# A change to a kernel

A Trainium2 kernel in raw Bass. Each change is traced through the code before it is run; then its result is given, and at the end why.

## The inputs

From the reference program:

~~~python
D_MODEL = 2048
BATCH = 1
SEQ = 256
DEPTH = 1
GRID_W = 64
CTX_LEN = 256
EPS = 1e-6
CONV_DIM = D_MODEL // 2
CONV_WIDTH = 31
SGU_DIM = D_MODEL // 2
SGU_CHUNK = 128
SGU_GROUPS = SGU_DIM // 128
NA_HEAD_DIM = 64
NA_HEADS = (D_MODEL // 2) // NA_HEAD_DIM
NA_DIM = NA_HEADS * NA_HEAD_DIM
NA_KH = 8
NA_KW = 16
N_BRANCH = 3
D_FF = 4 * D_MODEL
Q_OFF = 2 * CONV_DIM + 2 * SGU_DIM
K_OFF = Q_OFF + NA_DIM
V_OFF = K_OFF + NA_DIM
G_OFF = V_OFF + NA_DIM
IN_DIM = G_OFF + N_BRANCH * D_MODEL
NEG_INF = -1e30
DEPTH_2 = 2
DSW_HEADS = 8
DSW_HEAD_DIM = D_MODEL // 16
DSW_WIDTH = DSW_HEADS * DSW_HEAD_DIM
DSW_PATTERNS = ((128, 1), (512, 4), (2048, 16))
DSW_BLOCK = 128
GLA_HEADS = 4
GLA_DK = D_MODEL // 16
GLA_DV = D_MODEL // 8
GLA_QK_WIDTH = GLA_HEADS * GLA_DK
GLA_WIDTH = GLA_HEADS * GLA_DV
GLA_RANK = 16
GLA_TAU = 16.0
S5_WIDTH = D_MODEL // 2
S5_GROUP = 16
S5_GROUPS = S5_WIDTH // S5_GROUP
S5_STATE = 64
S5_DT_MIN = 1e-3
S5_DT_MAX = 1e-1
HGRN_HEADS = 8
CHUNK = 64
def setup_inputs(seed=0):
    out = dict(first_inputs(seed))
    for name, value in second_inputs(seed + 1).items():
        if name != "x":
            out[name + "_2"] = value
    return out
def setup_inputs(seed=0):
    import zlib
    import numpy as np
    out = dict(_drawn_inputs(seed))
    spreads = {}
    factors = {'b_in': 5.337,
     'conv_b': 8.0,
     'conv_ln_g': 3.045,
     'conv_ln_b': 8.0,
     'sgu_ln_b': 8.0,
     'na_rpb': 3.451,
     'b_o': 4.946,
     'b_ff1': 3.814,
     'b_ff2': 4.899,
     's5_b_glu_2': 3.553,
     'sgu_ln_g': 3.409}
    for name, (base, spread) in spreads.items():
        noise = np.random.default_rng([zlib.crc32(name.encode()), seed]).standard_normal(out[name].shape)
        drawn = base * np.exp(spread * noise) if base else spread * noise
        out[name] = jnp.asarray(drawn.astype(out[name].dtype))
    for name, factor in factors.items():
        out[name] = (out[name] * factor).astype(out[name].dtype)
    return out
~~~

## The kernel

This version passes the check below. Parts that the changes do not touch are left out, as marked.

~~~python
from contextlib import ExitStack, contextmanager
import numpy as np
import concourse.bass as bass
import concourse.mybir as mybir
F32 = mybir.dt.float32
I32 = mybir.dt.int32
ACT = mybir.ActivationFunctionType
ALU = mybir.AluOpType
AX_X = mybir.AxisListType.X
ds = bass.ds
P = 128
D = 2048
KT = D // P
HW = D // 2
HT = HW // P
T = 256
# ... lines 17 to 21 left out
GRID = 64
WIN = 16
NHEAD = 16
# ... lines 25 to 27 left out
LEVELS = 8
TWO_PI = 6.283185307179586
ROUND = 12582912.0
A1, A2, SU, SV, WQ, WK, WV, WG = 0, 1024, 2048, 3072, 4096, 5120, 6144, 7168
PACKS = (
    (("b_in", 104), ("norm1_g", 16), ("conv_b", 8)),
# ... lines 34 to 39 left out
COL = {}
# ... lines 41 to 45 left out
STREAM = (
    ("a2", "w_in", A2, 2, 16, 128), ("a1", "w_in", A1, 2, 16, 128),
    ("su", "w_in", SU, 2, 16, 128), ("sv", "w_in", SV, 2, 16, 128),
    ("q", "w_in", WQ, 2, 16, 128), ("k", "w_in", WK, 2, 16, 128), ("v", "w_in", WV, 2, 4, 512),
# ... lines 50 to 71 left out
assert len(CHUNK_AT) == 64
# ... lines 73 to 76 left out
    def __init__(self, sem, step=1):
        self.sem, self.step, self.n, self.round, self.per = sem, step, 0, None, 0
    def up(self):
        self.n += 1
        return self.step
    def now(self, more=0):
        n = (self.n + more) * self.step
        return n if self.round is None else self.round * (self.per * self.step) + n
    def next(self):
        self.n += 1
        return self.now()
@contextmanager
def rounds(eng, n, per):
# ... lines 90 to 94 left out
    for c, k in per.items():
        assert c.n - start[c] == k, (c.sem, c.n - start[c], k)
        c.round, c.n = None, start[c] + n * k
def program(nc, dram, out):
    ctx = ExitStack()
    with ctx:
        def sb(name, shape, dt=F32):
            return ctx.enter_context(nc.sbuf_tensor(name, shape, dt))
        ring = sb("ring", [P, 4, 2048])
        arena = sb("arena", [P, 41984])
        cols = sb("cols", [P, len(PACKS) * P])
# ... lines 106 to 112 stand in the diff
        gain = sb("gain", [P, 3, KT])
        taps = sb("taps", [P, HT, 32])
        bq = sb("bq", [P, HT])
        small = sb("small", [P, 16])
        s5p = sb("s5p", [P, 12, 32])
        psum = ctx.enter_context(nc.psum_tensor("psum", [P, 8, 512], F32))
# ... lines 119 to 134 left out
        WMASK = at(41840, GRID)
# ... lines 136 to 140 left out
        NQ, NK = at(12288, HT, T), at(14336, HT, 2 * T)
        ATT = NQ
# ... lines 143 to 145 left out
        BIAS = at(34032, NHEAD, 6, GRID)
# ... lines 147 to 158 left out
        LC, LMASK = at(32256, 2, T), at(32768, LEVELS, P)
# ... lines 160 to 170 left out
        QA, KA = at(10240, HT, T), at(12288, HT, T)
# ... lines 172 to 179 left out
        GLA = {"K": KB, "Q": QB, "V": VB, "D": GG, "F": at(24576, 1024), "A": at(23552, LEVELS, P),
# ... lines 181 to 194 left out
        HG = {"K": KH, "Q": QD, "V": ID, "D": FD, "F": at(8192, 1024), "A": at(38912, LEVELS, P),
# ... lines 196 to 199 left out
        def sem(name):
            if name not in sems:
                sems[name] = ctx.enter_context(nc.semaphore(name))
            return sems[name]
        class Counts(dict):
            def __missing__(self, name):
                self[name] = Count(sem(name), 16 if name.startswith("load") else 1)
                return self[name]
# ... lines 208 to 213 stand in the diff
            shape[axis] = n
            return a.broadcast_to(shape)
        def full(c, b):
            return f"bank{b}_full_for_{c}"
        def free(c, b):
            return f"bank{b}_read_by_{c}"
# ... lines 220 to 250 left out
        def _(pe):
# ... lines 252 to 292 left out
            def beside(name, x, c, side, N=T, mid=None):
                for q in range(4 * ROUNDS[name]):
                    one_slot(name, tiles_of(x), c, q % 4, N, mid=None if mid is None else (lambda q=q: mid(q)))
                    side(q)
# ... lines 297 to 309 left out
            def turn(pieces, b, c):
                take(b, c)
                for k, (piece, off) in enumerate(pieces):
                    r, m = piece.shape[0], piece.shape[1]
                    mm = pe.transpose(psum[0:m, b, off:off + r], piece, ident[0:r, 0:r])
                mm.then_inc(sem(full(c, b)), n[full(c, b)].up())
            def sum_rows(src, b, c, tiles):
                take(b, c)
                for k in range(tiles):
                    mm = pe.matmul(psum[:, b, 0:T], ones[:, :], src[:, k, :], start=(k == 0), stop=(k == tiles - 1))
# ... lines 320 to 333 left out
                b = 2 + j % 2
                take(b, "dve")
                for m in range(4):
                    mm = pe.matmul(psum[:, b, 2 * m:2 * m + 2], MODROW[:, j % 2, m * P:(m + 1) * P], pick[:, :],
                                   start=True, stop=True)
                mm.then_inc(sem(full("dve", b)), n[full("dve", b)].up())
# ... lines 340 to 346 stand in the diff
            n["load_packs"].n = sum(len(p) for p in PACKS)
            pe.wait_ge(sem("load_packs"), n["load_packs"].now())
            for j in range(5):
                rows = sum(r for _, r in PACKS[j])
                turn([(PACK[j][0:rows, :], 0)], 4 + j % 2, "dve")
            pe.wait_ge(sem("pick_ready"), n["pick_ready"].next())
# ... lines 353 to 379 left out
            def alone(q):
# ... lines 381 to 392 left out
            def beside_k(q):
# ... lines 394 to 405 left out
                elif q == 4:
                    n["sgu_turned"].n += 6
                    pe.wait_ge(sem("sgu_turned"), n["sgu_turned"].now())
                    for g in range(HT):
                        b = 4 + g % 2
                        take(b, "dve")
                        for t in range(2):
                            o = psum[:, b, t * P:(t + 1) * P]
                            pe.matmul(o, VT[:, t, g * P:(g + 1) * P], WST[:, g, :], start=True, stop=False)
                            mm = pe.matmul(o, ident[0:HT, g:g + 1].broadcast_to([HT, P]), SGB[0:HT, :], start=False,
# ... lines 416 to 423 left out
            beside("a2", HL, "act", alone)
            beside("a1", HL, "dve", beside_a1)
            beside("su", HL, "act", beside_su)
            beside("sv", HL, "act", alone)
            beside("q", HL, "act", alone)
# ... lines 429 to 441 left out
                            if s == k == 3:
                                mm.then_inc(sem(full("act", 4 * half + t)), n[full("act", 4 * half + t)].up())
                    if half == 0 and s == 1:
                        mod_sums(7)
                    elif half == 1 and s == 2:
                        mod_sums(0)
# ... lines 448 to 463 stand in the diff
                    pe.wait_ge(sem("probs_ready"), n["probs_ready"].next())
                    turn([(PR[:, p % 2, h, k * P:(k + 1) * P], k * P) for k in range(4)], 6 + h, "act")
            def values(p):
                i, b = p // 2, p % 2
                for h in range(2):
                    pe.wait_ge(sem(free("act", 6 + h)), n[full("act", 6 + h)].now(1))
# ... lines 470 to 476 left out
            def beside_gates(base):
                def side(q):
                    t = base + q - 4
# ... lines 480 to 495 left out
            beside("out_att", ATT, "dve", beside_gates(64))
            pe.wait_ge(sem("mixed"), n["mixed"].next())
            stationary("o", MIX, "dve")
            def rms(sq, tiles):
                pe.wait_ge(sem("squares_ready"), n["squares_ready"].next())
                sum_rows(sq, 4, "dve", tiles)
# ... lines 502 to 541 left out
            def level_scores(f, h, b):
                o = (h % 4) * T
                for half in range(2):
                    take(4 + half, "dve")
                    for l in range(4 * half, 4 * half + 4):
                        r = slice(b * P, (b + 1) * P)
# ... lines 548 to 577 left out
                                       sq[:, (h0 + h) * each + e, :], start=(e == 0), stop=(e == each - 1))
                    if h % 2 == 1:
                        mm.then_inc(sem(full("dve", b)), n[full("dve", b)].up())
            def dil_scores(i):
                if i < 3:
                    pe.wait_ge(sem(free("act", i)), n[full("act", i)].now(0 if i == 2 else 1))
# ... lines 584 to 597 stand in the diff
                turn([(DP[:, i % 2, k * P:(k + 1) * P], k * P) for k in range(3)], 6, "act")
            def dil_values(i):
                pe.wait_ge(sem(free("act", 6)), n[full("act", 6)].now(1))
                take(7, "dve")
                v = [VA[:, t, i * P:(i + 1) * P] for t in range(2)]
                pe.matmul(psum[:, 7, 0:P], v[0], PTD[:, 0:P], start=True, stop=True)
# ... lines 604 to 606 left out
            def beside_ab(base):
                def side(q):
                    t = base + q
# ... lines 610 to 644 left out
            beside_tokens("vb", H2, "act", alone)
# ... lines 646 to 656 left out
            def s5_inputs(ut):
# ... lines 658 to 660 left out
                for j in range(4):
                    r = slice(32 * j, 32 * j + 32)
# ... lines 663 to 667 left out
            def s5_outputs(half):
                pe.wait_ge(sem("states_ready"), n["states_ready"].next())
                for q in range(4):
# ... lines 671 to 673 left out
                    for j in range(4):
                        r = slice(32 * j, 32 * j + 32)
# ... lines 676 to 727 left out
        def _(act):
            n = Counts()
            A = act.activation
# ... lines 731 to 739 left out
            def beside(name, fn, side):
                for q in range(4 * ROUNDS[name]):
                    s = q % 4
                    act.wait_ge(sem(full("act", s)), n[full("act", s)].next())
                    fn(q // 4, s).then_inc(sem(free("act", s)), n[free("act", s)].up())
                    side(q)
            def one(t, k):
                return t[:, ds(k, 1), :].rearrange("p a t -> p (a t)")
# ... lines 748 to 763 left out
            for q in range(2):
                A(cvec[:, :, q], craw[:, q, :], ACT.Silu).then_inc(sem("scalar_step"), n["scalar_step"].up())
                act.wait_ge(sem("scalar_step"), n["scalar_step"].now())
            act.sem_inc(sem("cvec_ready"), n["cvec_ready"].up())
            def root(what=RS):
                act.wait_ge(sem("norm_var"), n["norm_var"].next())
                A(what, what, ACT.Sqrt).then_inc(sem("norm_std"), n["norm_std"].up())
            def token_squares(nat, junk, at_):
                for t in range(2):
                    A(junk[:, t, :], nat[:, t, :], ACT.Square, accum_out=small[:, at_ + t:at_ + t + 1]).then_inc(
                        sem("token_squares"), n["token_squares"].up())
            def mod_row(j):
# ... lines 776 to 779 left out
                A(MODROW[:, b, :], psum[:, b, :], ACT.Copy).then_inc(sem(free("act", b)), n[free("act", b)].up())
# ... lines 781 to 785 left out
            for k in range(0, KT, 2):
                b = 6 + (k // 2) % 2
                act.wait_ge(sem(full("act", b)), n[full("act", b)].next())
                A(X[:, k:k + 2, :], psum[:, b, :].rearrange("p (a t) -> p a t", a=2), ACT.Copy).then_inc(
# ... lines 790 to 794 left out
            def tokens(dst, toks=2):
                return lambda i, s: A(dst[:, :, ds(i * 512 + s * P, P)],
                                      psum[:, s, 0:toks * P].rearrange("p (t c) -> p t c", t=toks), ACT.Copy)
            def tiles(name, dst, func, bias=None, scale=1.0):
                def fn(i, s):
                    for m in range(WIDE[name]):
                        k = i * (4 * WIDE[name]) + (s * WIDE[name] + m)
                        kw = {} if bias is None else {"bias": bias[0][:, ds(i * (4 * WIDE[name]) + (
                            s * WIDE[name] + m + bias[1]), 1)]}
                        ins = A(one(dst, k), psum[:, s, m * T:(m + 1) * T], func, scale=scale, **kw)
                    return ins
                return fn
            def alone(q):
# ... lines 808 to 814 left out
            beside("a2", tiles("a2", CV, ACT.Sigmoid, (cols, COL["b_in"] + A2 // P)), beside_a2)
            settled("sig_ready")
            for q in range(8):
                b = 4 + q % 2
                act.wait_ge(sem(full("act", b)), n[full("act", b)].next())
                for m in range(2):
                    k = 2 * q + m
                    ins = A(H[:, k, T:2 * T], psum[:, b, m * T:(m + 1) * T], ACT.Identity, scale=gain[:, 1, k:k + 1],
                            bias=mod[:, k, 1:2])
                ins.then_inc(sem(free("act", b)), n[free("act", b)].up())
            settled("ctx_normed", range(4, 6))
            def beside_su(q):
                if q < 2:
                    b = 4 + q
                    act.wait_ge(sem(full("act", b)), n[full("act", b)].next())
                    A(WST[:, 4 * q:4 * q + 4, :], psum[:, b, :].rearrange("p (g q) -> p g q", g=4), ACT.Copy).then_inc(
                        sem("sgu_turned"), n["sgu_turned"].up())
                    act.wait_ge(sem("sgu_turned"), n["sgu_turned"].now())
                    act.sem_inc(sem(free("act", b)), n[free("act", b)].up())
            beside("su", tiles("su", ZU, ACT.Gelu_apprx_tanh, (cols, COL["b_in"] + SU // P)), beside_su)
# ... lines 835 to 841 stand in the diff
                elif q == 3:
                    for j in range(0, HT, 2):
                        b = 4 + (j // 2) % 2
                        act.wait_ge(sem(full("act", b)), n[full("act", b)].next())
                        A(VT[:, :, j * P:(j + 2) * P], psum[:, b, :].rearrange("p (t m) -> p t m", t=2),
                          ACT.Copy).then_inc(sem("sgu_turned"), n["sgu_turned"].up())
                        act.wait_ge(sem("sgu_turned"), n["sgu_turned"].now())
                        act.sem_inc(sem(free("act", b)), n[free("act", b)].up())
            beside("k", lambda i, s: A(one(NK, i * 4 + s), psum[:, s, :], ACT.Identity,
                                       bias=cols[:, ds(i * 4 + (COL["b_in"] + WK // P + s), 1)]), beside_k)
            act.wait_ge(sem("conv_normed"), n["conv_normed"].next())
            A(CV, CV, ACT.Silu).then_inc(sem("conv_ready"), n["conv_ready"].up())
            act.wait_ge(sem("conv_ready"), n["conv_ready"].now())
            for half in range(2):
                for t in range(4):
                    b = 4 * half + t
                    act.wait_ge(sem(full("act", b)), n[full("act", b)].next())
                    A(NV[:, t, half * 512:half * 512 + 512], psum[:, b, :], ACT.Copy).then_inc(
                        sem(free("act", b)), n[free("act", b)].up())
            settled("qkv_ready", range(8))
            def exps(p):
                act.wait_ge(sem("scores_max"), n["scores_max"].next())
                for h in range(2):
                    A(PR[:, p % 2, h, :], psum[:, 4 + h, :], ACT.Exp, bias=small[:, 8 + h:9 + h],
                      accum_out=small[:, 10 + h:11 + h]).then_inc(sem("exp_done"), n["exp_done"].up())
            def take_turned(p):
                for h in range(2):
                    act.wait_ge(sem(full("act", 6 + h)), n[full("act", 6 + h)].next())
                    A(PT[:, h, :], psum[:, 6 + h, :], ACT.Copy).then_inc(
                        sem(free("act", 6 + h)), n[free("act", 6 + h)].up())
            def beside_gates(base):
                def side(q):
                    t = base + q - 4
# ... lines 875 to 879 left out
            def gate(name, k0, base):
                beside(name, tiles(name, GATE, ACT.Sigmoid, (cols, COL["b_in"] + (WG + k0) // P)), beside_gates(base))
# ... lines 882 to 904 left out
            def table_steps(part):
                if part == 0:
                    act.wait_ge(sem("counts_ready"), n["counts_ready"].next())
                    A(LC, LC, ACT.Ln).then_inc(sem("counts_ln"), n["counts_ln"].up())
                elif part == 1:
                    act.wait_ge(sem("s5_dt"), n["s5_dt"].next())
                    A(s5p[:, 2, :], s5p[:, 2, :], ACT.Exp).then_inc(sem("s5_act"), n["s5_act"].up())
                    act.wait_ge(sem("s5_dt"), n["s5_dt"].next())
                    A(s5p[:, 3, :], s5p[:, 3, :], ACT.Exp).then_inc(sem("scalar_step"), n["scalar_step"].up())
                    act.wait_ge(sem("scalar_step"), n["scalar_step"].now())
                    A(s5p[:, 5, :], s5p[:, 5, :], ACT.Sin).then_inc(sem("scalar_step"), n["scalar_step"].up())
                    act.wait_ge(sem("scalar_step"), n["scalar_step"].now())
                    A(s5p[:, 4, :], s5p[:, 4, :], ACT.Sin).then_inc(sem("s5_act"), n["s5_act"].up())
                elif part == 5:
                    act.wait_ge(sem("gamma_in"), n["gamma_in"].next())
                    A(small[:, 0:16], small[:, 0:16], ACT.Exp).then_inc(sem("gamma_exp"), n["gamma_exp"].up())
            per = {n[f("act", s)]: 1 for s in range(4) for f in (full, free)} | {n["hidden_raw"]: 4, n["hidden_taken"]: 4}
            for part in range(8):
                with rounds(act, 2, per) as i:
                    for s in range(4):
                        act.wait_ge(sem(full("act", s)), n[full("act", s)].next())
                        act.wait_ge(sem("hidden_taken"), n["hidden_taken"].next())
                        A(RELU[:, s, :], psum[:, s, 0:T], ACT.Relu,
                          bias=cols[:, ds(i * 4 + (8 * part + COL["b_ff1"] + s), 1)]).then_inc(
# ... lines 929 to 935 left out
            A(GLO[0:16, :], psum[0:16, 4, 0:T], ACT.Copy).then_inc(sem("low_ready"), n["low_ready"].up())
            act.wait_ge(sem("low_ready"), n["low_ready"].now())
            act.sem_inc(sem(free("act", 4)), n[free("act", 4)].up())
            def qkb(i, s):
                if i == 0:
                    return A(QB[:, s, :], psum[:, s, 0:T], ACT.Copy, scale=float(P) ** -0.5)
                return A(KB[:, s, :], psum[:, s, 0:T], ACT.Copy)
            def decay_steps(q):
                if q == 4:
                    act.wait_ge(sem("decay_in"), n["decay_in"].next())
                    A(GTMP, GTMP, ACT.Exp, scale=-1.0).then_inc(sem("scalar_step"), n["scalar_step"].up())
                    act.wait_ge(sem("scalar_step"), n["scalar_step"].now())
                    A(GTMP, GTMP, ACT.Ln, bias=1.0).then_inc(sem("decay_ln"), n["decay_ln"].up())
                elif q == 5:
                    act.wait_ge(sem("decay_in"), n["decay_in"].next())
                    A(GG, GG, ACT.Exp, scale=-1.0 / 16.0).then_inc(sem("decay_exp"), n["decay_exp"].up())
            beside("qkb", qkb, decay_steps)
            settled("qkb_ready")
            beside("vb", tokens(VB), alone)
            settled("vb_ready")
            def dil_exps(i):
                act.wait_ge(sem("scores_max"), n["scores_max"].next())
                b = 4 + i % 2
                for h, r in enumerate((slice(0, P), slice(P, P + T))):
                    A(DP[:, i % 2, r], psum[:, b, r], ACT.Exp, bias=small[:, h:h + 1],
                      accum_out=small[:, 4 + h:5 + h]).then_inc(sem("exp_done"), n["exp_done"].up())
            def dil_turned(i):
                act.wait_ge(sem(full("act", 6)), n[full("act", 6)].next())
                A(PTD, psum[:, 6, 0:384], ACT.Copy).then_inc(sem(free("act", 6)), n[free("act", 6)].up())
            def beside_ab(base):
                def side(q):
                    t = base + q
# ... lines 968 to 978 left out
            beside("qa", tiles("qa", QA, ACT.Copy, scale=float(P) ** -0.5), beside_ab(8))
            settled("qa_ready")
            beside("ka", tiles("ka", KA, ACT.Copy), beside_ab(16))
            settled("ka_ready")
            beside("gate_ab", tiles("gate_ab", GATE2, ACT.Silu), beside_ab(24))
            root()
            def s5_inputs(ut):
                for j in range(4):
                    b = 4 + j
                    act.wait_ge(sem(full("act", b)), n[full("act", b)].next())
                    A(SX[ut // 4][:, :, 4 * (ut % 4) + j], psum[:, b, :].rearrange("p (c m r) -> p c r m", c=2, r=4),
# ... lines 990 to 1008 left out
            beside("u", tiles("u", SU5, ACT.Copy), beside_u)
            beside("fd", tiles("fd", FD, ACT.Sigmoid), beside_fd)
            settled("fd_ready")
            beside("qd", tiles("qd", QD, ACT.Silu), alone)
            settled("qd_ready")
            beside("id", tokens(ID), alone)
            settled("id_ready")
            act.wait_ge(sem("s5_sum"), n["s5_sum"].next())
            A(Y5, Y5, ACT.Gelu_apprx_tanh).then_inc(sem("s5_gelu"), n["s5_gelu"].up())
            beside("gate_cd", tiles("gate_cd", GATE3, ACT.Silu), beside_gate)
            beside("glu", tiles("glu", SIG, ACT.Sigmoid, (cols, COL["s5_b_glu_2"])), beside_glu)
# ... lines 1020 to 1022 left out
            for t in range(2):
                for k in range(0, KT, 4):
                    b = (k // 4) % 4
                    act.wait_ge(sem(full("act", b)), n[full("act", b)].next())
                    A(OUTB[:, t, k * P:(k + 4) * P], psum[:, b, :], ACT.Copy).then_inc(
# ... lines 1028 to 1032 left out
        def _(pool):
            n = Counts()
            pool.memset(cvec[:, :, :], 0.0).then_inc(sem("cvec_zero"), n["cvec_zero"].up())
            pool.memset(ident[:, :], 0.0).then_inc(sem("pool_step"), n["pool_step"].up())
            pool.wait_ge(sem("pool_step"), n["pool_step"].now())
            pool.memset(ones[:, :], 1.0).then_inc(sem("consts_ready"), n["consts_ready"].up())
            pool.wait_ge(sem("consts_ready"), n["consts_ready"].now())
            pool.affine_select(out=ident[:, :], in_=ident[:, :], compare_op=ALU.not_equal, fill=1.0, base=0,
# ... lines 1041 to 1054 stand in the diff
                           dram["na_rpb"].rearrange("h d k -> (h d) k").rearrange("(p a) k -> p a k", a=2)).then_inc(
                sem("load_rpb"), 16)
            pool.wait_ge(sem("load_rpb"), 16)
            pool.dma_start(bias_rows.rearrange("h d k -> (h d) k").rearrange("(p a) k -> p a k", a=2),
                           padrow[:, :, :]).then_inc(sem("load_rows"), 16)
            pool.wait_ge(sem("load_rows"), 16)
            pool.memset(WMASK, 0.0).then_inc(sem("pool_step"), n["pool_step"].up())
            pool.wait_ge(sem("pool_step"), n["pool_step"].now())
            for r in range(2):
                q = slice(64 * r, 64 * r + 64)
                pool.affine_select(out=WMASK[q, 0:48], in_=WMASK[q, 0:48], compare_op=ALU.is_ge, fill=NEG,
                                      base=WIN // 2 - (GRID - 1), pattern=[[1, 48]], channel_multiplier=1).then_inc(
                    sem("pool_step"), n["pool_step"].up())
                pool.wait_ge(sem("pool_step"), n["pool_step"].now())
                pool.affine_select(out=WMASK[q, 16:64], in_=WMASK[q, 16:64], compare_op=ALU.is_ge, fill=NEG,
                                      base=WIN // 2 - 1 - 16 + GRID - 1, pattern=[[-1, 48]], channel_multiplier=-1).then_inc(
                    sem("pool_step" if r == 0 else "window_mask"), n["pool_step" if r == 0 else "window_mask"].up())
                pool.wait_ge(sem("pool_step" if r == 0 else "window_mask"), n["pool_step" if r == 0 else "window_mask"].now())
# ... lines 1073 to 1082 left out
            for h in range(NHEAD):
                for r in range(2):
                    src = bass.AP(bias_rows.tensor, h * DRS * PADW + (5 - r) * PADW,
                                  [[1, GRID], [PADW, 6], [1, GRID]])
                    pool.dma_start(BIAS[64 * r:64 * r + 64, h, :, :], src).then_inc(sem("load_bias"), 16)
            def numbers():
                pool.wait_ge(sem("mixed"), n["mixed"].next())
                pool.iota(DIFF, pattern=[[P, 2], [-1, T]], base=0, channel_multiplier=1).then_inc(
                    sem("iotas"), n["iotas"].up())
                pool.wait_ge(sem("iotas"), n["iotas"].now())
                pool.iota(IDX[:, 0, :], pattern=[[1, P]], base=0, channel_multiplier=0).then_inc(
                    sem("iotas"), n["iotas"].up())
                pool.wait_ge(sem("iotas"), n["iotas"].now())
                pool.iota(IDX[:, 1, :], pattern=[[0, P]], base=0, channel_multiplier=1).then_inc(
                    sem("iotas"), n["iotas"].up())
                pool.wait_ge(sem("iotas"), n["iotas"].now())
                pool.iota(IDX[:, 2, :], pattern=[[1, P]], base=0, channel_multiplier=-1).then_inc(
# ... lines 1100 to 1103 left out
        def _(v):
# ... lines 1105 to 1108 left out
            def evac(name, fn, steps=0):
                per = {n["vector_step"]: steps} | {n[f("dve", s)]: 1 for s in range(4) for f in (full, free)}
# ... lines 1111 to 1119 left out
            def beside(name, fn, side):
                for q in range(4 * ROUNDS[name]):
                    v.wait_ge(sem(full("dve", q % 4)), n[full("dve", q % 4)].next())
                    fn(q // 4, q % 4)
                    side(q)
            def one(t, k):
                return t[:, ds(k, 1), :].rearrange("p a t -> p (a t)")
            n["consts_ready"].n = 2
            v.wait_ge(sem("consts_ready"), n["consts_ready"].now())
            v.tensor_reduce(pick[:, :], ident[:, :].rearrange("p (g c) -> p c g", g=4)[:, 0:2, :], AX_X, ALU.add).then_inc(
# ... lines 1130 to 1146 left out
                v.tensor_tensor(SQT, x, x, ALU.mult).then_inc(sem("vector_step"), n["vector_step"].up())
                v.wait_ge(sem("vector_step"), n["vector_step"].now())
                v.tensor_tensor(total[:, 0, :], total[:, 0, :], SQT, ALU.add).then_inc(
                    sem("vector_step"), n["vector_step"].up())
                v.wait_ge(sem("vector_step"), n["vector_step"].now())
            def no_squares(total=SUMSQ):
                v.memset(total, 0.0).then_inc(sem("vector_step"), n["vector_step"].up())
                v.wait_ge(sem("vector_step"), n["vector_step"].now())
# ... lines 1155 to 1164 left out
                        sem("vector_step"), n["vector_step"].up())
                    v.wait_ge(sem("vector_step"), n["vector_step"].now())
# ... lines 1167 to 1182 left out
                    sem("vector_step"), n["vector_step"].up())
                v.wait_ge(sem("vector_step"), n["vector_step"].now())
# ... lines 1185 to 1187 left out
            def lead_columns(j):
                b, c = 2 + j % 2, 4 * lead_block(j)
                v.wait_ge(sem(full("dve", b)), n[full("dve", b)].next())
                v.tensor_tensor(mod[:, c:c + 4, :], psum[:, b, 0:8].rearrange("p (a c) -> p a c", c=2),
                                over(col("b_mod", c, 4), 2, 2), ALU.add).then_inc(
                    sem(free("dve", b)), n[free("dve", b)].up())
                v.wait_ge(sem(free("dve", b)), n[free("dve", b)].now())
            def lead_gains(i):
                for q in range(2):
                    v.scalar_tensor_tensor(out=gain[:, q, 4 * i:4 * i + 4], in0=mod[:, 16 + 4 * i:20 + 4 * i, q], scalar=1.0,
                                           in1=col("norm1_g", 4 * i, 4), op0=ALU.add, op1=ALU.mult).then_inc(
                        sem("vector_step"), n["vector_step"].up())
                v.wait_ge(sem("vector_step"), n["vector_step"].now())
# ... lines 1201 to 1227 left out
            v.tensor_scalar(bq[:, :], col("b_in", WQ // P, HT), 0.125, None, ALU.mult).then_inc(
# ... lines 1229 to 1249 left out
            def mod_columns(i, b):
                c = 32 + KT * i
                v.wait_ge(sem(full("dve", b)), n[full("dve", b)].next())
                v.tensor_tensor(mod[:, c:c + KT, 0], psum[:, b, 0:KT], col("b_mod", c, KT), ALU.add).then_inc(
# ... lines 1254 to 1264 left out
            v.memset(U[:, :, T + PAD:T + 2 * PAD], 0.0).then_inc(sem("vector_step"), n["vector_step"].up())
            v.wait_ge(sem("vector_step"), n["vector_step"].now())
            v.wait_ge(sem("sig_ready"), n["sig_ready"].next())
            def glu_in(i, s):
                v.scalar_tensor_tensor(out=U[:, ds(i * 4 + s, 1), PAD:PAD + T].rearrange("p a t -> p (a t)"),
                                               in0=psum[:, s, 0:T],
                                               scalar=cols[:, ds(i * 4 + (COL["b_in"] + A1 // P + s), 1)],
                                               in1=one(CV, i * 4 + s), op0=ALU.add, op1=ALU.mult).then_inc(
# ... lines 1273 to 1275 left out
            def tap(m):
                j, k = m // HT, m % HT
                if j == 0:
                    v.tensor_scalar(CV[:, k, :], U[:, k, 0:T], taps[:, k, 0:1], col("conv_b", k), ALU.mult,
                                    ALU.add).then_inc(sem("vector_step"), n["vector_step"].up())
                else:
                    v.wait_ge(sem("vector_step"), n["vector_step"].now(1 - HT))
                    v.scalar_tensor_tensor(out=CV[:, k, :], in0=U[:, k, j:j + T], scalar=taps[:, k, j:j + 1],
                                           in1=CV[:, k, :], op0=ALU.mult, op1=ALU.add).then_inc(
                        sem("vector_step"), n["vector_step"].up())
# ... lines 1286 to 1294 left out
            v.wait_ge(sem("vector_step"), n["vector_step"].now())
# ... lines 1296 to 1303 left out
                        sem("vector_step"), n["vector_step"].up())
                    v.wait_ge(sem("vector_step"), n["vector_step"].now())
                    v.tensor_tensor(sq, z, z, ALU.mult).then_inc(sem("squares_ready"), n["squares_ready"].up())
                return centre
            def layer_norm_scale(z, g, b_):
                finish_root(5, HW)
                v.tensor_tensor(z, z, over(RS, HT), ALU.mult).then_inc(sem("vector_step"), n["vector_step"].up())
                v.wait_ge(sem("vector_step"), n["vector_step"].now())
                for k in range(HT):
                    ins = v.tensor_scalar(z[:, k, :], z[:, k, :], col(g, k), col(b_, k), ALU.mult, ALU.add)
                ins.then_inc(sem("vector_step"), n["vector_step"].up())
                v.wait_ge(sem("vector_step"), n["vector_step"].now())
# ... lines 1316 to 1347 left out
            v.scalar_tensor_tensor(out=gain[:, 2, :], in0=mod[:, 64:64 + KT, 0], scalar=1.0, in1=col("norm2_g", 0, KT),
                                   op0=ALU.add, op1=ALU.mult).then_inc(sem("vector_step"), n["vector_step"].up())
            v.wait_ge(sem("vector_step"), n["vector_step"].now())
            n["load_bias"].n += 32
            v.wait_ge(sem("load_bias"), n["load_bias"].now())
            v.wait_ge(sem("window_mask"), n["window_mask"].next())
# ... lines 1354 to 1362 stand in the diff
                v.wait_ge(sem("exp_done"), n["exp_done"].now())
                for h in range(2):
                    v.sem_inc(sem(free("dve", 4 + h)), n[free("dve", 4 + h)].up())
                v.reciprocal(small[:, 12:14], small[:, 10:12]).then_inc(sem("vector_step"), n["vector_step"].up())
                v.wait_ge(sem("vector_step"), n["vector_step"].now())
                for h in range(2):
                    v.tensor_scalar(PR[:, p % 2, h, :], PR[:, p % 2, h, :], small[:, 12 + h:13 + h], None,
                                    ALU.mult).then_inc(sem("probs_ready"), n["probs_ready"].up())
# ... lines 1371 to 1378 stand in the diff
                    if 0 < t <= 32 and t % 2 == 0:
                        attended(t // 2 - 1)
                    if 0 <= t < 32 and t % 2 == 0:
                        soften(t // 2)
                    if t == 32:
                        v.wait_ge(sem(free("dve", 6)), n[free("dve", 6)].now())
                        v.sem_inc(sem("att_ready"), n["att_ready"].up())
                return side
            def branch(name, first, base):
                v.wait_ge(sem("gate_ready"), n["gate_ready"].next())
                def fn(i, s):
                    p = psum[:, s, :].rearrange("p (m t) -> p m t", m=2)
                    g = GATE[:, ds(i * 8 + 2 * s, 2), :]
                    m = MIX[:, ds(i * 8 + 2 * s, 2), :]
# ... lines 1393 to 1398 left out
                        v.tensor_tensor(m, m, g, ALU.add).then_inc(sem("vector_step"), n["vector_step"].up())
                        v.wait_ge(sem("vector_step"), n["vector_step"].now())
                beside(name, fn, beside_gates(base))
# ... lines 1402 to 1412 left out
            def residual(m0, bias):
                def fn(i, s):
                    v.tensor_scalar(TMP[:, 0, :], psum[:, s, 0:T],
                                            cols[:, ds(i * 4 + (COL[bias] + s), 1)],
                                            mod[:, ds(i * 4 + (m0 + s), 1), 0:1].rearrange("p a b -> p (a b)"),
                                            ALU.add, ALU.mult).then_inc(sem(free("dve", s)), n[free("dve", s)].up())
                    v.wait_ge(sem(free("dve", s)), n[free("dve", s)].now())
                    x = one(X, i * 4 + s)
                    v.tensor_tensor(x, x, TMP[:, 0, :], ALU.add).then_inc(sem("vector_step"), n["vector_step"].up())
                    v.wait_ge(sem("vector_step"), n["vector_step"].now())
# ... lines 1423 to 1425 left out
            evac("o", residual(32, "b_o"), steps=12)
# ... lines 1427 to 1429 left out
            def step(ins):
                ins.then_inc(sem("vector_step"), n["vector_step"].up())
            def done():
                v.wait_ge(sem("vector_step"), n["vector_step"].now())
# ... lines 1434 to 1436 left out
            def masks():
# ... lines 1438 to 1451 left out
                step(v.tensor_scalar(LC, CNT, 1.0, None, ALU.max))
# ... lines 1453 to 1458 left out
                step(v.tensor_copy(LMASK[:, 0, :], ident[:, :]))
                done()
                for l in range(1, LEVELS):
                    s_ = float(2 ** (l - 1))
                    step(v.scalar_tensor_tensor(out=LMASK[:, l, :], in0=IDXF[:, 0, :], scalar=s_, in1=IDXF[:, 1, :],
                                                op0=ALU.is_ge, op1=ALU.mult))
                    done()
                    step(v.scalar_tensor_tensor(out=LMASK[:, l, :], in0=IDXF[:, 0, :], scalar=2 * s_,
                                                in1=LMASK[:, l, :], op0=ALU.is_lt, op1=ALU.mult))
# ... lines 1468 to 1474 stand in the diff
                              over(S5DT[0:32, :], 64, 2)).then_inc(sem("dt_spread"), n["dt_spread"].up())
                v.wait_ge(sem("dt_spread"), n["dt_spread"].now())
            col5 = lambda k: s5p[:, k, :]
            def s5_scalars():
                v.wait_ge(sem(full("dve", 4)), n[full("dve", 4)].next())
                v.tensor_copy(s5p[:, 0:3, :], psum[:, 4, 0:96].rearrange("p (a b) -> p a b", a=3)).then_inc(
# ... lines 1481 to 1519 left out
            def s5_b(c):
# ... lines 1521 to 1526 left out
                for a in range(2):
                    r = slice(64 * a, 64 * a + 64)
# ... lines 1529 to 1576 left out
            def lower_bound():
                g0, g1 = col("hgrn_gamma_2", 0, HT), col("hgrn_gamma_2", HT, HT)
# ... lines 1579 to 1610 left out
            for part in range(8):
                with rounds(v, 2, {n["hidden_raw"]: 4, n["hidden_taken"]: 4}) as i:
                    for s in range(4):
                        v.wait_ge(sem("hidden_raw"), n["hidden_raw"].next())
                        v.tensor_tensor(one(HID, i * 4 + (8 * part + s)), RELU[:, s, :], RELU[:, s, :], ALU.mult).then_inc(
# ... lines 1616 to 1621 left out
            with rounds(v, ROUNDS["ff2"] // 2, per) as i:
                for q in range(2):
                    v.wait_ge(sem(full("dve", q)), n[full("dve", q)].next())
                    v.tensor_scalar(TMP2, psum[:, q, 0:T], cols[:, ds(i * 2 + (COL["b_ff2"] + q), 1)],
                                            mod[:, ds(i * 2 + (80 + q), 1), 0:1].rearrange("p a b -> p (a b)"),
                                            ALU.add, ALU.mult).then_inc(sem(free("dve", q)), n[free("dve", q)].up())
                    v.wait_ge(sem(free("dve", q)), n[free("dve", q)].now())
                    x = one(X, i * 2 + q)
                    v.tensor_tensor(x, x, TMP2, ALU.add).then_inc(sem("vector_step"), n["vector_step"].up())
                    v.wait_ge(sem("vector_step"), n["vector_step"].now())
                    square(x)
            rms_norm(X, X, 4, lambda k: col("final_g", k), None)
            rms_norm(X, H2, 4, lambda k: col("norm_g_2", k), None, summed=False)
# ... lines 1635 to 1645 left out
                        v.wait_ge(sem("vector_step"), n["vector_step"].now(-1))
# ... lines 1647 to 1654 left out
            def mask_scores(f, h, b):
                a = f["A"]
# ... lines 1657 to 1688 left out
            def head_scale(y, sq, each, name, k0):
# ... lines 1690 to 1692 left out
                for h in range(4):
                    for e in range(each):
                        k = h * each + e
                        step(v.scalar_tensor_tensor(out=y[:, k, :], in0=y[:, k, :], scalar=col(name, k0 + k),
                                                    in1=sq[:, h, :], op0=ALU.mult, op1=ALU.mult))
                done()
            for p in range(2):
# ... lines 1700 to 1702 left out
                for m in range(2):
                    step(v.tensor_scalar(g[:, m, :], x[:, m, :], col("gla_b_gate_2", 2 * p + m), None, ALU.add))
# ... lines 1705 to 1712 left out
            v.wait_ge(sem("decay_ln"), n["decay_ln"].next())
            v.tensor_tensor(GG, GG, GTMP, ALU.add).then_inc(sem("decay_in"), n["decay_in"].up())
            v.wait_ge(sem("decay_in"), n["decay_in"].now())
            v.wait_ge(sem("decay_exp"), n["decay_exp"].next())
            v.wait_ge(sem("qkb_ready"), n["qkb_ready"].next())
            levels(GLA, 0)
# ... lines 1719 to 1724 stand in the diff
                n["exp_done"].n += 2
                v.wait_ge(sem("exp_done"), n["exp_done"].now())
                v.sem_inc(sem(free("dve", b)), n[free("dve", b)].up())
                step(v.reciprocal(small[:, 6:8], small[:, 4:6]))
                done()
                step(v.tensor_scalar(DP[:, i % 2, 0:P], DP[:, i % 2, 0:P], small[:, 6:7], None, ALU.mult))
# ... lines 1731 to 1757 left out
            def add_in(i, s):
                x = one(X, i * 4 + s)
# ... lines 1760 to 1763 left out
            evac("ab_out", add_in, steps=8)
            rms_norm(X, H2, 4, lambda k: col("norm_g_2", KT + k), None)
# ... lines 1766 to 1768 left out
                v.wait_ge(sem("vector_step"), n["vector_step"].now(-1))
# ... lines 1770 to 1773 left out
                v.wait_ge(sem("vector_step"), n["vector_step"].now(-1))
                step(v.tensor_tensor(t[1], src[0], a[1], ALU.mult))
                v.wait_ge(sem("vector_step"), n["vector_step"].now(-1))
# ... lines 1777 to 1780 left out
            def scan(half):
                js = slice(16 * half, 16 * half + 16)
# ... lines 1783 to 1821 left out
            for half in range(2):
                for q in range(4):
# ... lines 1824 to 1827 left out
                    step(v.scalar_tensor_tensor(
                        out=inner(Y5[:, ut, :]), in0=inner(SU5[:, ut, :]), scalar=col("s5_d_2", ut),
# ... lines 1830 to 1871 left out
            evac("cd_out", add_in, steps=8)
            rms_norm(X, FIN, 4, lambda k: col("final_g_2", k), None)
            v.sem_inc(sem("y_used"), n["y_used"].up())
NAMES = ("x", "c", "ctx", "c_ctx", "w_mod", "b_mod", "norm1_g", "norm2_g", "w_in", "b_in", "conv_w", "conv_b",
# ... lines 1876 to 1901 left out
~~~

## The check

Each version is built for the chip and then run in the instruction-level simulator with its race detector on. The run must end, and the outputs must be finite and agree with the reference within bounds. A version can fail by a data race, a semaphore race, a deadlock, NaN or inf, wrong values, a read of memory that it has not written, or a refusal by the build. The simulator fills memory that was never written with NaN and refuses most reads of bytes that still belong to an earlier tile.

## Change 1, to the kernel above

~~~diff
--- before.py
+++ after.py
@@ -106,7 +106,6 @@
         mod = sb("mod", [P, 96, 2])
         ident = sb("ident", [P, P])
         ones = sb("ones", [P, P])
-        mirror = sb("mirror", [P, P])
         cvec = sb("cvec", [P, KT, 32])
         craw = sb("craw", [P, 2, KT])
         pick = sb("pick", [P, 2])
@@ -208,6 +207,11 @@
         block = ctx.enter_context(nc.Block())
         def col(name, k=0, n=1):
             return cols[:, COL[name] + k:COL[name] + k + n]
+        def turned(ap):
+            r = ap.rearrange("p (r c) -> p r c", c=GRID)
+            steps = [list(v) for v in r.ap]
+            assert steps[-1] == [1, GRID]
+            return bass.AP(r.tensor, r.offset + GRID - 1, steps[:-1] + [[-1, GRID]])
         def over(ap, n, axis=1):
             a = ap.unsqueeze(axis)
             shape = [int(v) for v in a.shape]
@@ -340,7 +344,7 @@
             def turn_tokens(nat, k, b, c):
                 turn([(nat[:, t, (k + m) * P:(k + m + 1) * P], m * T + t * P) for m in range(2) for t in range(2)],
                      b, c)
-            n["consts_ready"].n = 4
+            n["consts_ready"].n = 2
             pe.wait_ge(sem("consts_ready"), n["consts_ready"].now())
             pe.wait_ge(sem("cvec_ready"), n["cvec_ready"].next())
             lead(0)
@@ -448,16 +452,12 @@
             def scores(p):
                 i, b = p // 2, p % 2
                 if p == 0:
-                    pe.wait_ge(sem("bias_masked"), n["bias_masked"].next())
                     pe.wait_ge(sem("qkv_ready"), n["qkv_ready"].next())
                 for h in range(2):
                     take(4 + h, "dve")
                 for h in range(2):
                     r = slice(64 * h, 64 * h + 64)
-                    pe.matmul(psum[:, 4 + h, :], NQ[r, i, b * P:(b + 1) * P], NK[r, i, :], start=True, stop=False)
-                for h in range(2):
-                    pe.matmul(psum[:, 4 + h, 0:T], mirror[:, :],
-                              BIAS[:, 2 * i + h, 2 - 2 * b:6 - 2 * b, :].rearrange("p a b -> p (a b)"), start=False,
+                    pe.matmul(psum[:, 4 + h, :], NQ[r, i, b * P:(b + 1) * P], NK[r, i, :], start=True,
                               stop=True).then_inc(sem(full("dve", 4 + h)), n[full("dve", 4 + h)].up())
             def turn_probs(p):
                 for h in range(2):
@@ -584,14 +584,11 @@
                 elif i == 3:
                     pe.wait_ge(sem("ka_ready"), n["ka_ready"].next())
                 if i == 0:
-                    pe.wait_ge(sem("masks_ready"), n["masks_ready"].next())
                     pe.wait_ge(sem("qa_ready"), n["qa_ready"].next())
                 b = 4 + i % 2
                 take(b, "dve")
-                pe.matmul(psum[:, b, 0:P], QA[:, i, 0:P], KA[:, i, 0:P], start=True, stop=False)
-                pe.matmul(psum[:, b, 0:P], ident[:, :], LC[:, 0, 0:P], start=False, stop=True)
-                pe.matmul(psum[:, b, P:P + T], QA[:, i, P:T], KA[:, i, :], start=True, stop=False)
-                pe.matmul(psum[:, b, P:P + T], ident[:, :], LC[:, 1, :], start=False, stop=True).then_inc(
+                pe.matmul(psum[:, b, 0:P], QA[:, i, 0:P], KA[:, i, 0:P], start=True, stop=True)
+                pe.matmul(psum[:, b, P:P + T], QA[:, i, P:T], KA[:, i, :], start=True, stop=True).then_inc(
                     sem(full("dve", b)), n[full("dve", b)].up())
             def dil_turn(i):
                 pe.wait_ge(sem("probs_ready"), n["probs_ready"].next())
@@ -835,7 +832,8 @@
             beside("sv", tiles("sv", ZV, ACT.Gelu_apprx_tanh, (cols, COL["b_in"] + SV // P)), alone)
             settled("uv_ready")
             act.wait_ge(sem("bq_ready"), n["bq_ready"].next())
-            beside("q", tiles("q", NQ, ACT.Identity, (bq, 0), 0.125), alone)
+            beside("q", lambda i, s: A(turned(one(NQ, i * 4 + s)), psum[:, s, 0:T].rearrange("p (r c) -> p r c", c=GRID),
+                                       ACT.Identity, scale=0.125, bias=bq[:, ds(i * 4 + s, 1)]), alone)
             def beside_k(q):
                 if q == 1 or q == 6:
                     root()
@@ -1041,14 +1039,6 @@
                                   pattern=[[-1, P]], channel_multiplier=1).then_inc(
                 sem("consts_ready"), n["consts_ready"].up())
             pool.wait_ge(sem("consts_ready"), n["consts_ready"].now())
-            pool.memset(mirror[:, :], 0.0).then_inc(sem("pool_step"), n["pool_step"].up())
-            pool.wait_ge(sem("pool_step"), n["pool_step"].now())
-            for r in range(2):
-                q = slice(64 * r, 64 * r + 64)
-                pool.affine_select(out=mirror[q, q], in_=mirror[q, q], compare_op=ALU.not_equal, fill=1.0,
-                                      base=1 - GRID, pattern=[[1, 64]], channel_multiplier=1).then_inc(
-                    sem("consts_ready"), n["consts_ready"].up())
-                pool.wait_ge(sem("consts_ready"), n["consts_ready"].now())
             pool.memset(padrow[:, :, :], 0.0).then_inc(sem("pool_step"), n["pool_step"].up())
             pool.wait_ge(sem("pool_step"), n["pool_step"].now())
             pool.dma_start(padrow[:, :, 48:48 + DCS],
@@ -1354,9 +1344,15 @@
             bv = at(34032, NHEAD * 6, GRID)
             v.tensor_tensor(bv, bv, over(WMASK, NHEAD * 6), ALU.add).then_inc(
                 sem("bias_masked"), n["bias_masked"].up())
+            v.wait_ge(sem("bias_masked"), n["bias_masked"].now())
             def soften(p):
+                i, b = p // 2, p % 2
                 for h in range(2):
                     v.wait_ge(sem(full("dve", 4 + h)), n[full("dve", 4 + h)].next())
+                v.tensor_tensor(psum[:, 4:6, 0:T], psum[:, 4:6, 0:T],
+                                BIAS[:, 2 * i:2 * i + 2, 2 - 2 * b:6 - 2 * b, :].rearrange("p h a b -> p h (a b)"),
+                                ALU.add).then_inc(sem("vector_step"), n["vector_step"].up())
+                v.wait_ge(sem("vector_step"), n["vector_step"].now())
                 v.tensor_reduce(small[:, 8:10], psum[:, 4:6, :], AX_X, ALU.max, negate=True).then_inc(
                     sem("scores_max"), n["scores_max"].up())
                 n["exp_done"].n += 2
@@ -1371,8 +1367,9 @@
             def attended(p):
                 i, b = p // 2, p % 2
                 v.wait_ge(sem(full("dve", 6)), n[full("dve", 6)].next())
-                v.tensor_scalar(ATT[:, i, b * P:(b + 1) * P], psum[:, 6, b * P:(b + 1) * P], col("b_in", WV // P + i),
-                                None, ALU.add).then_inc(sem(free("dve", 6)), n[free("dve", 6)].up())
+                v.tensor_scalar(turned(ATT[:, i, b * P:(b + 1) * P]),
+                                psum[:, 6, b * P:(b + 1) * P].rearrange("p (r c) -> p r c", c=GRID),
+                                col("b_in", WV // P + i), None, ALU.add).then_inc(sem(free("dve", 6)), n[free("dve", 6)].up())
             def beside_gates(base):
                 def side(q):
                     t = base + q - 4
@@ -1468,7 +1465,6 @@
                     done()
                 v.wait_ge(sem("counts_ln"), n["counts_ln"].next())
                 TT(LC, LC, MASK, ALU.add)
-                v.sem_inc(sem("masks_ready"), n["masks_ready"].up())
                 n["load_s5"].n += 3
                 v.wait_ge(sem("load_s5"), n["load_s5"].now())
                 v.tensor_copy(S5N[0:32, 2 * P:3 * P].rearrange("p (a b) -> p a b", a=2),
@@ -1719,6 +1715,9 @@
             def dil_soften(i):
                 b = 4 + i % 2
                 v.wait_ge(sem(full("dve", b)), n[full("dve", b)].next())
+                step(v.tensor_tensor(psum[:, b, 0:P], psum[:, b, 0:P], LC[:, 0, 0:P], ALU.add))
+                step(v.tensor_tensor(psum[:, b, P:P + T], psum[:, b, P:P + T], LC[:, 1, :], ALU.add))
+                done()
                 v.tensor_reduce(small[:, 0:1], psum[:, b, 0:P], AX_X, ALU.max, negate=True)
                 v.tensor_reduce(small[:, 1:2], psum[:, b, P:P + T], AX_X, ALU.max, negate=True).then_inc(
                     sem("scores_max"), n["scores_max"].up())
~~~

### Trace

1. Hunks in order.
- The `mirror` SBUF tensor goes (512 bytes per partition freed).
- New helper `turned(ap)`: splits the free dim into 64-wide groups and steps each by -1.
- PE `consts_ready` count goes 4 to 2.
- `scores`: the `bias_masked` wait and the mirror matmul go; the QK matmul takes `stop=True` and the increment of `full("dve", 4+h)`.
- `dil_scores`: the `masks_ready` wait and two `ident` x `LC` matmuls go.
- ACT "q": writes NQ through `turned`.
- Pool: the mirror memset and two selects go.
- Vector: `bias_masked` self-wait, and an in-place add of BIAS into banks 4 and 5.
- `attended`: writes ATT through `turned`.
- `masks_ready` increment goes.
- `dil_soften`: two in-place LC adds in bank b.

2. `consts_ready`. Pool now raises it at `memset(ones)` (1) and at the `ident` select (2). PE waits 2 and the vector engine already sets `n["consts_ready"].n = 2`. Both selects that gave 3 and 4 are gone, so no printed waiter asks for more than 2. `pool_step` loses one increment, but its counts come from `up()`/`now()`, so the padrow wait follows. The removed self-waits only guarded `mirror`; padrow is a different tensor.

3. `turned` on NQ. ACT `beside` passes `q // 4` with q a Python integer, so k is static, 0 to 7. `one(NQ, k)` is [128, 256] with unit step; the split gives [row,128],[64,4],[1,64]. The assertion holds, and the offset moves to +63 with step -1. Group 0 then writes elements 63..0, group 3 writes 255..192, all inside the 256. Dim 0 still steps one row, as the Trainium skill's SBUF page requires. Source `psum[:, s, 0:T]` is [128,4,64], the same shape. All fp32, so alignment holds.

4. Does `i*4+s` equal the old tile index? The old form is `i*(4*WIDE)+s*WIDE+m`. "q" has 2 rounds, 8 slots, and HT is 8 tiles, so one tile per slot. First trip k=0, middle trip i=1,s=0 gives 4, last trip 7. Bias column `bq[:, k]` and scale 0.125 match the old arguments; `bq_ready` is still waited.

5. Algebra of the mirror. The old select put 1 where p + j = 63 inside each 64-block, so row m received BIAS row mirror(m). Now row m of the scores holds query mirror(m) and gets BIAS row m: the same pairs, with rows permuted. Softmax works per row. After the turn, PT columns carry query mirror(m), so bank 6 columns do too. `attended` writes column m of each 64-group at 63-m, restoring natural order. For b=0 the ATT block is columns 0..127, for b=1 128..255; each splits into two groups of 64, matching the source [128,2,64]. The per-partition bias is indifferent to column order.

6. ATT is NQ. Does `attended(p)` overwrite queries still to be read? It writes tile i, block b, the exact range that `scores(p)` read, after `full("dve", 6)` of that p, which follows those scores through exps and probs. `scores(p+1)` reads the other block or the next tile. The reversed range has the same extent, so this is closed by the range itself.

7. The in-place bias add. `psum[:, 4:6, 0:T]` is [128,2,256]. BIAS slice [128,2,4,64] merges (steps 64 and 1) to [128,2,256]; for b=0 the rows are 2..5, for b=1 0..3, inside 6. i=7 reads heads 14 and 15, inside 16. Only one PSUM tensor input, fp32 output to PSUM: legal by the Trainium skill's PSUM page. Columns 256..511 (context keys) got no bias before either.

8. Can PE or ACT touch banks 4 and 5 during that add? The vector engine first waits both `full("dve", 4+h)`. PE rewrites them only after `take(4 + h, "dve")`, whose free increments come after `exp_done`. ACT reads after `scores_max`, raised by the reduce. Between add and reduce the line `v.wait_ge(sem("vector_step"), n["vector_step"].now())` covers the same-engine read-after-write, which the Trainium skill's vector page says needs a semaphore.

9. What else did PE's `bias_masked` wait order? For p=0, scores write banks 4 and 5, last used by ACT for NV; `settled("qkv_ready", range(8))` and the kept `qkv_ready` wait cover this. The BIAS read moved to the vector engine, which now waits for its own `bias_masked` at 1, itself after `load_bias` and `window_mask`. ACT writes PR only after `scores_max`, later on the vector queue than the mask add. GATE's address is left out; its first four slots (t negative) preceded this wait in any case.

10. Accumulation bits. Scores: one start/stop matmul of 512 columns per bank. Dilated: columns 0..127 with start, then 128..383 with start in the same bank. The second clears bits, not data, and nothing accumulates afterwards, so the first result survives.

11. `dil_soften`. Bank b is full by one increment on the second matmul; PE matmuls complete in order, so both are there. Adds use `LC[:, 0, 0:P]` [128,128] and `LC[:, 1, :]` [128,256], disjoint columns. `done()` waits for the latest count, covering both, before the reduces. ACT reads after `scores_max`; PE waits for the free.

12. Is LC final and alive? Its last write `TT(LC, LC, MASK, ALU.add)` is on the vector queue; TT's definition is left out, but formerly a bare `sem_inc` after it released PE, so its completion had to be inside TT. The read of LC moves from PE to the slightly later soften. LC occupies 32256..32767; the printed writers nearby (LMASK from 32768, BIAS from 34032, HG "A" from 38912) miss it. Any writer on unseen lines cannot be judged.

13. Do extra `vector_step` increments break a `rounds` assertion? Soften runs inside `beside_gates`, called from unrolled code, not `evac`. The printed `steps=12` and `steps=8` belong to `evac` of "o", "ab_out", "cd_out", which carry no soften. The added groups end with full waits, so the later relative `now(-1)` waits are not weakened.

14. No printed line fails. The riskiest new access is the vector write into banks 4 and 5, closed by the `vector_step` wait and the two full waits; next is LC's longer life, open only on unseen lines. The forecast is a pass, with some doubt left for negative-step operands and the omitted address map.

Verdict before the run: it passes the check (chance of passing: 84 in 100).

### Result

The version passed the check. It also gave the right result on a Trainium2 chip.

## Why change 1 passed

A near version failed with a data race:

~~~text
RaceCondition: Single-core race (core 0)
READ(arena) without proper synchronization with prior op WRITE(arena) which is DVE instruction #420, but this READ is only synchronized with DVE instructions through #419.
Prior Instruction I-11715 : DVE TensorTensor wait:S[window_mask]>=1 out=[dt.float32@arena_set+34032:[[41984, 128], [1, 6144]]] in=[dt.float32@arena_set+34032:[[41984, 128], [1, 6144]], dt.float32@arena_set+41840:[[41984, 128], [0, 96], [1, 64]]] op=AluOpType.add  update:S[bias_masked]++1
[cut]
~~~

From that version to this one:

~~~diff
--- before.py
+++ after.py
@@ -1345,4 +1345,5 @@
             v.tensor_tensor(bv, bv, over(WMASK, NHEAD * 6), ALU.add).then_inc(
                 sem("bias_masked"), n["bias_masked"].up())
+            v.wait_ge(sem("bias_masked"), n["bias_masked"].now())
             def soften(p):
                 i, b = p // 2, p % 2
~~~

The weakest place is the first read of `BIAS` after the mask add. Before the change PE read it, behind `pe.wait_ge(sem("bias_masked"), n["bias_masked"].next())`. The change drops that wait and moves the read to the vector engine, in `soften`, right behind the add that writes the same bytes. The `full("dve", 4 + h)` waits do not cover it, since PE no longer waits for the mask. The line that does is `v.wait_ge(sem("bias_masked"), n["bias_masked"].now())`.

The near version lacks only that line. Its message names the prior write, a DVE TensorTensor on `arena_set+34032` that updates `bias_masked`, as instruction #420, with the read synchronized only through #419. The reader is cut off; likely it is the new add in `soften(0)`, reading `BIAS[:, 0:2, 2:6, :]`.

The deciding rule is a skill page's, and the message applies it: on the vector engine program order does not make a read after a write safe; a semaphore wait does. The new PSUM adds keep it too: a `vector_step` wait stands before the max in `soften`, and `done()` before the reduces in `dil_soften`. This version also gave the right result on a chip; the near version on a chip is not run.

The trace in hindsight. The forecast was right. Step 9 decided it: it saw that the `BIAS` read moved to the vector engine and that this engine "now waits for its own `bias_masked` at 1". Steps 8 and 11 closed the same hazard for the in-place PSUM adds. Step 14 ranked the PSUM add as riskiest, while the near run broke at the `BIAS` read. Steps 9 and 12 leaned on left-out lines for GATE's address, the end of `TT` and other writers over `LC`. The passing run settles for these inputs the negative-step operands and the longer life of `LC`.

To carry over. When an operand's read moves from another engine to the one that wrote it, and the other engine's wait goes, check for a semaphore wait between write and read on that engine; vector queue order does not replace it.
